# A change to a kernel

A Trainium2 kernel in Tile. Each change is traced through the code before it is run; then its result is given, and at the end why.

## The inputs

From the reference program:

~~~python
D_MODEL = 1024
BATCH = 1
SEQ = 2048
DEPTH = 1
GLA_HEADS = 4
GLA_DV = 96
GLA_DK = 48
GLA_QK = GLA_HEADS * GLA_DK
GLA_WIDTH = GLA_HEADS * GLA_DV
GLA_RANK = 16
GLA_TAU = 16.0
GLA_CHUNK = 64
DSA_HEADS = 4
DSA_HEAD_DIM = 64
DSA_WIDTH = DSA_HEADS * DSA_HEAD_DIM
DSA_IDX_HEADS = 8
DSA_IDX_DIM = 32
DSA_TOPK = 256
DSA_QBLOCK = 128
S5_GROUPS = 24
S5_GROUP_CH = 16
S5_STATE = 64
S5_WIDTH = S5_GROUPS * S5_GROUP_CH
D_MIX = GLA_WIDTH + DSA_WIDTH + S5_WIDTH
IN_SIZES = (GLA_QK, GLA_QK, GLA_WIDTH, GLA_RANK, GLA_WIDTH,
            DSA_WIDTH, DSA_WIDTH, DSA_WIDTH, DSA_IDX_HEADS * DSA_IDX_DIM, DSA_IDX_DIM, DSA_IDX_HEADS,
            S5_WIDTH)
D_IN = 2616
MOE_GROUPS = 4
MOE_EXPERTS_PER_GROUP = 8
MOE_EXPERTS = MOE_GROUPS * MOE_EXPERTS_PER_GROUP
MOE_TOPK = 2
MOE_HIDDEN = 512
MOE_BLOCK = 128
RMS_EPS = 1e-6
kernel_name = 'hybrid_gla_dsa_s5_hier_moe_block'
~~~

The reference program's inputs, by name, type and shape:

~~~text
x: float32 [1, 2048, 1024]
c: float32 [1, 1024]
ada_w: float32 [1, 1024, 6144]
ada_b: float32 [1, 6144]
norm1_g: float32 [1, 1024]
w_in: float32 [1, 1024, 2616]
gla_gate_w: float32 [1, 16, 192]
gla_gate_b: float32 [1, 192]
gla_norm_g: float32 [1, 96]
dsa_norm_g: float32 [1, 256]
s5_a_re: float32 [1, 24, 64]
s5_a_im: float32 [1, 24, 64]
s5_log_step: float32 [1, 24]
s5_b_re: float32 [1, 24, 64, 16]
s5_b_im: float32 [1, 24, 64, 16]
s5_c_re: float32 [1, 24, 16, 64]
s5_c_im: float32 [1, 24, 16, 64]
s5_d: float32 [1, 24, 16]
s5_glu_w: float32 [1, 384, 384]
s5_glu_b: float32 [1, 384]
s5_norm_g: float32 [1, 384]
w_out: float32 [1, 1024, 1024]
norm2_g: float32 [1, 1024]
router_grp_w: float32 [1, 1024, 4]
router_grp_b: float32 [1, 4]
router_exp_w: float32 [1, 1024, 32]
router_exp_b: float32 [1, 32]
exp_w_gate: float32 [1, 32, 1024, 512]
exp_w_up: float32 [1, 32, 1024, 512]
exp_w_down: float32 [1, 32, 512, 1024]
final_norm_g: float32 [1024]
~~~

## The kernel

This version passes the check below. Parts that the changes do not touch are left out, as marked.

~~~python
import math
from itertools import chain, islice
from statistics import NormalDist
from contextlib import ExitStack
import concourse.bass as bass
import concourse.tile as tile
from concourse import mybir
F32 = mybir.dt.float32
F32R = mybir.dt.float32r
BF = mybir.dt.bfloat16
I32 = mybir.dt.int32
U32 = mybir.dt.uint32
AF = mybir.ActivationFunctionType
OP = mybir.AluOpType
AX = mybir.AxisListType.X
PSUM = bass.MemoryType.PSUM
DRAM = bass.MemoryType.DRAM
P = 128
T = 2048
# ... lines 20 to 32 left out
def body(tc, x, c, ada_w, ada_b, norm1_g, w_in, gla_gate_w, gla_gate_b, gla_norm_g, dsa_norm_g,
# ... lines 34 to 39 left out
    V, S, G, TE = nc.vector, nc.scalar, nc.gpsimd, nc.tensor
    con = es.enter_context(tc.tile_pool(name="con", bufs=1))
    dr = es.enter_context(tc.tile_pool(name="dr", bufs=1, space=DRAM))
    def rsqrt_(pool, ms, n, tag, rows=P, eng=None):
# ... lines 44 to 46 left out
        t_ = pool.tile([P, n], F32, name="rs_t", tag=tag + "_t")
        sh, y, t, ms = sh[:rows], y_[:rows], t_[:rows], ms[:rows]
        V.tensor_scalar(sh, ms.bitcast(I32), 1, None, op0=OP.logical_shift_right)
# ... lines 50 to 57 left out
    G.iota(jmp, pattern=[[1, P]], base=0, channel_multiplier=-1)
    ident = con.tile([P, P], F32, name="ident")
    V.tensor_scalar(ident, jmp, 0.0, None, op0=OP.is_equal)
# ... lines 61 to 71 left out
    S.activation(th, cc, AF.Tanh, scale=0.5)
    V.scalar_tensor_tensor(cc, th, 1.0, cc, op0=OP.add, op1=OP.mult)
    sc = con.tile([P, KD], F32, name="sc")
    V.tensor_scalar(sc, cc, 0.5, None, op0=OP.mult)
# ... lines 76 to 95 left out
    def modulate_sum(u, pool):
        cs = slice(2 * D + u * 256, 2 * D + u * 256 + 256)
# ... lines 98 to 125 left out
    def split(dst_hi, dst_lo, src):
        S.activation(dst_hi, src, AF.Copy)
        V.tensor_sub(dst_lo, src, dst_hi.bitcast(F32))
    def mm3(ps, st, mv, k, last, first=0, **kw):
        TE.matmul(ps, st[0], mv[0], start=(k == first), stop=False, **kw)
        TE.matmul(ps, st[0], mv[1], start=False, stop=False, **kw)
        TE.matmul(ps, st[1], mv[0], start=False, stop=(k == last), **kw)
    def load_split(stage, dst, segs, n, off=0, tag="wstage", bufs=2, eng=None):
        kn = KD * P // max(n, P) // (2 if n % P else 1)
        kn = 1 << (kn.bit_length() - 1)
        for k0 in range(0, KD, kn):
            w = stage.tile([P, KD * P], F32, name="wstage", tag=tag, bufs=bufs)[:, 0:kn * n].rearrange(
                "p (k c) -> p k c", k=kn)
            for src, c0 in segs:
                nc.sync.dma_start(w[:, :, c0:c0 + src.shape[2]], src[:, k0:k0 + kn])
            d = [z[:, k0:k0 + kn, off:off + n] for z in dst]
            S.activation(d[0], w, AF.Copy)
# ... lines 143 to 146 left out
    def tok_weights(job, w2, stage, **kw):
        off, segs = 0, []
        for src, n, _, _ in job:
            segs.append((wsrc[:, :, src:src + n], off))
# ... lines 151 to 159 left out
    def tok_store(job, b, pool, ps):
        ot = pool.tile([P, 512], F32, name="ot", bufs=2)
        off = 0
        for _, n, dst, c0 in job:
            o, p_ = ot[:, off:off + n], ps[:, off:off + n]
            if dst is r_d:
                S.activation(o, p_, AF.Tanh, scale=0.5)
                V.scalar_tensor_tensor(o, o, 1.0, p_, op0=OP.add, op1=OP.mult)
            else:
                S.activation(o, p_, AF.Copy)
            nc.sync.dma_start(dst[b * P:(b + 1) * P, c0:c0 + n], o)
# ... lines 171 to 176 left out
    G.iota(iota8, pattern=[[1, 8]], base=0, channel_multiplier=0, allow_small_or_imprecise_dtypes=True)
# ... lines 178 to 186 left out
    G.iota(eps, pattern=[[1, T]], base=0, channel_multiplier=0, allow_small_or_imprecise_dtypes=True)
# ... lines 188 to 192 left out
    def scores(b, iqs, i):
        nk = (b + 1) * P
        sb = ts_.tile([P, T], F32, name="sb", bufs=2)
        for g0 in range(0, nk, GS * 512):
            gl = min(GS * 512, nk - g0)
            gs = slice(g0, g0 + gl)
            for h in range(8):
# ... lines 200 to 205 left out
                S.activation(rl[:, :gl], pi[:, :gl], AF.Relu, scale=iwa[:, b, h:h + 1])
# ... lines 207 to 210 left out
        for fn, acc in ((AF.Square, ssq), (AF.Copy, smu)):
# ... lines 212 to 253 left out
    def prep(ch):
# ... lines 255 to 269 left out
        for k0 in range(0, KD, 4):
            ht = s1.tile([P, KD * P], F32, name="ht", tag="ht").rearrange("p (k c) -> p k c", c=C1)
            for k in range(k0, k0 + 4):
# ... lines 273 to 275 left out
                S.activation(ht[:, k - k0], pt, AF.Identity, scale=gain[:, k:k + 1], bias=modc[:, 0, k:k + 1])
# ... lines 277 to 283 left out
        for m in (2, 0, 1):
# ... lines 285 to 290 left out
            if m < 2:
                qh = s1.tile([P, 2, C1], F32R, name="qh", bufs=1)
                split(qh[:, 0], qh[:, 1], pp)
                for h in range(0, 4, 2):
# ... lines 295 to 298 left out
                    if h:
                        S.activation(iqs[:, m * 4 + h:m * 4 + h + 2], pq, AF.Copy)
                    else:
                        V.tensor_copy(iqs[:, m * 4 + h:m * 4 + h + 2], pq)
            else:
# ... lines 304 to 309 left out
                S.activation(lr, pp[32:48], AF.Copy)
# ... lines 311 to 316 left out
                S.activation(iwa[:, ch * 2:ch * 2 + 2], pw, AF.Abs, scale=1.0 / 16.0)
                S.activation(iws[:, ch * 2:ch * 2 + 2], pw, AF.Sign)
                yield
    def tok1(ch):
        xh, xl, _ = st_[ch]
        for i in range(2):
            cs = slice(i * P, (i + 1) * P)
# ... lines 324 to 359 left out
    sc_ = scx.enter_context(tc.tile_pool(name="s5c", bufs=1))
# ... lines 361 to 375 left out
    def sweep2(job, last=False):
# ... lines 377 to 384 left out
        else:
# ... lines 386 to 388 left out
            for k0 in range(0, KD, 2):
                for j in range(2):
                    S.activation(wv[j][:, k0:k0 + 2, :, 48:], zz[:, k0:k0 + 2], AF.Copy)
# ... lines 392 to 395 left out
                S.activation(d[0], w, AF.Copy)
                (G, V)[k0 // 2 % 2].tensor_sub(d[1], w, d[0].bitcast(F32))
        for ch in range(T // C1):
# ... lines 399 to 403 left out
            if feat:
                ft = fp.tile([P, 4, C1], F32, name="ft", bufs=2)
                pps = [fpp.tile([P, 2, C1], F32, name="pp", bufs=PPB) for m in range(2)]
                for z in range(2):
                    for m in range(4):
                        for k in range(z * 4, z * 4 + 4):
                            mm3(pps[m // 2][:, m % 2], [w[:, k, m * P:(m + 1) * P] for w in w2],
                                (xx[0][z][:, k % 4], xx[1][z][:, k % 4]), k, KD - 1, -1 if m % 2 else 0,
                                skip_group_check=True)
                        if m % 2:
                            if z:
                                S.activation(ft[:, m - 1:m + 1], pps[m // 2], AF.Copy)
                            yield
                nc.sync.dma_start(job[1][:, :, t0:t0 + C1].rearrange("m p t -> p m t"), ft)
            else:
                N = sum(n for _, n, _, _ in job)
                pjs = [fpp.tile([P, 512], F32, name="pj", bufs=PJB)[:, :N] for i in range(2)]
                for z in range(2):
                    for i in range(2):
                        cs = slice(i * P, (i + 1) * P)
# ... lines 424 to 441 left out
    def gates():
        with tc.tile_pool(name="gg", bufs=1, side="right") as gg, \
                tc.tile_pool(name="ggp", bufs=2, space=PSUM, side="right") as ggp:
# ... lines 445 to 457 left out
            for t0 in range(0, T, H2):
                lr = gg.tile([16, H2], F32, name="lr")
                nc.sync.dma_start(lr, lr_d[:, t0:t0 + H2])
                for p_ in range(2):
                    ta = gg.tile([P, H2], F32, name="ta")
                    tm = gg.tile([P, H2], F32, name="tm")
                    for c0 in range(0, H2, CH):
                        cs = slice(c0, c0 + CH)
                        pg = ggp.tile([P, CH], F32, name="pg")
                        TE.matmul(pg, wg[:, 2 * p_:2 * p_ + 2].rearrange("r h d -> r (h d)"), lr[:, cs], start=True,
                                  stop=True)
                        S.activation(ta[:, cs], pg, AF.Abs, bias=gb2[:, p_:p_ + 1])
                        V.tensor_scalar(tm[:, cs], pg, gb2[:, p_:p_ + 1], 0.0, op0=OP.add, op1=OP.min)
                    S.activation(ta, ta, AF.Exp, scale=-1.0)
                    S.activation(ta, ta, AF.Ln, bias=1.0)
                    V.tensor_sub(tm, tm, ta)
                    for c0 in range(0, H2, CH):
                        cs = slice(c0, c0 + CH)
                        V.tensor_tensor_scan(ta[:, cs], rst, tm[:, cs], 0.0, op0=OP.mult, op1=OP.add)
                    nc.sync.dma_start(bc_d[p_, :, t0:t0 + H2], ta)
                    yield
    LC, NG, GC, NS = 8, 24, 16, 64
    NCK = T // LC
    GB = 6
# ... lines 482 to 485 left out
    pa, pb = [sc_.tile([P, LC + 1, NG], F32, name=n_) for n_ in ("pa", "pb")]
    par, pbr = [sc_.tile([P, LC, NG], F32, name=n_) for n_ in ("par", "pbr")]
    epw = sc_.tile([P, 8, 2, NG], F32, name="epw")
# ... lines 489 to 493 left out
    def params():
        with tc.tile_pool(name="s5a", bufs=1, side="right") as s5, \
                tc.tile_pool(name="s5ap", bufs=1, space=PSUM, side="right") as s5p:
            def s24(nm):
                return s5.tile([NG, NS], F32, name=nm, tag="n_" + nm, bufs=1)
# ... lines 499 to 501 left out
            dt = s5.tile([NG, 1], F32, name="dt", bufs=1)
            nc.sync.dma_start(dt, s5_log_step[0].rearrange("(g o) -> g o", o=1))
            def exp_(o, v, shape):
                n_, r_, w_ = [s5.tile(shape, F32, name=f"ex{j}", tag=f"ex{j}_{shape[1]}", bufs=1) for j in range(3)]
                e_ = s5.tile(shape, I32, name="exi", tag=f"exi_{shape[1]}", bufs=1)
                V.tensor_scalar(n_, v, 1.0 / math.log(2.0), None, op0=OP.mult)
                V.tensor_scalar(n_, n_, -126.0, 127.0, op0=OP.max, op1=OP.min)
                V.tensor_scalar(n_, n_, 12582912.0, None, op0=OP.add)
                V.tensor_scalar(n_, n_, -12582912.0, None, op0=OP.add)
                V.scalar_tensor_tensor(r_, n_, -0.693359375, v, op0=OP.mult, op1=OP.add)
                V.scalar_tensor_tensor(r_, n_, 0.693359375 - math.log(2.0), r_, op0=OP.mult, op1=OP.add)
                V.tensor_scalar(r_, r_, -1.0, 1.0, op0=OP.max, op1=OP.min)
                V.tensor_scalar(w_, r_, 1.0 / 5040, None, op0=OP.mult)
                for c_k in (720, 120, 24, 6, 2, 1):
                    V.scalar_tensor_tensor(w_, w_, 1.0 / c_k, r_, op0=OP.add, op1=OP.mult)
                V.tensor_scalar(n_, n_, 127.0, None, op0=OP.add)
                V.tensor_copy(e_, n_)
                V.tensor_scalar(e_, e_, 23, None, op0=OP.logical_shift_left)
                V.scalar_tensor_tensor(o, w_, 1.0, e_.bitcast(F32), op0=OP.add, op1=OP.mult)
            exp_(dt, dt, [NG, 1])
            x1, x2, q, z, den, t1 = s24("x1"), s24("x2"), s24("q"), s24("z"), s24("den"), s24("t1")
            nat = s5.tile([NG, 7, 2, NS], F32, name="nat", bufs=1)
            V.tensor_scalar(x1, ar, dt, None, op0=OP.mult)
            V.tensor_scalar(x2, ai, dt, None, op0=OP.mult)
            def sincos(ang, mul):
# ... lines 527 to 535 left out
                S.activation(co, z, AF.Sin, scale=0.5)
# ... lines 537 to 572 left out
            t2 = s5.tile([P, NG], F32, name="t2", bufs=1)
# ... lines 574 to 584 left out
            t5 = s5.tile([P, 2, NG], F32, name="t5", bufs=1)
            V.tensor_copy(epw[:, 0], prm[:, 5:7])
            for j in range(8):
                if j:
                    V.tensor_mul(t5, epw[:, j - 1], epw[:, j - 1])
                    V.tensor_sub(epw[:, j, 0], t5[:, 0], t5[:, 1])
                    V.scalar_tensor_tensor(epw[:, j, 1], epw[:, j - 1, 0], 2.0, epw[:, j - 1, 1], op0=OP.mult,
                                           op1=OP.mult)
                V.tensor_mul(t5, epw[:, j], epw[:, j])
                V.tensor_add(t2, t5[:, 0], t5[:, 1])
                V.tensor_scalar(t2, t2, -0.5, 1.5, op0=OP.mult, op1=OP.add)
                V.tensor_mul(epw[:, j, 0], epw[:, j, 0], t2)
                V.tensor_mul(epw[:, j, 1], epw[:, j, 1], t2)
# ... lines 598 to 600 left out
            cn = s5.tile([P, 3, 2, P], F32, name="cn", bufs=1)
# ... lines 602 to 612 left out
            R0, R1 = [s5.tile([P, NG, GC], F32, name=f"br{j}", bufs=1) for j in range(2)]
# ... lines 614 to 620 left out
            t3 = s5.tile([P, NG, GC], F32, name="t3", bufs=1)
# ... lines 622 to 637 left out
    G.iota(iota32, pattern=[[1, NE]], base=0, channel_multiplier=0, allow_small_or_imprecise_dtypes=True)
    tokc = con.tile([P, NB], F32, name="tokc")
    G.iota(tokc, pattern=[[P, NB]], base=0, channel_multiplier=1, allow_small_or_imprecise_dtypes=True)
    tab0 = []
    def empty_lists():
        with tc.tile_pool(name="ini", bufs=1, side="right") as ini:
# ... lines 644 to 671 left out
        G.iota(cl, pattern=[[P, n_b]], base=b0 * P + 1, channel_multiplier=1, allow_small_or_imprecise_dtypes=True)
# ... lines 673 to 680 left out
        V.scalar_tensor_tensor(hb, sd, 7.0, mu, op0=OP.mult, op1=OP.add)
# ... lines 682 to 745 left out
            V.max(tops[:, n], pen[:, :nk])
            yield
        if act:
            wa, la = w[:, 0:act], lo[:, 0:act]
            for j, d in ((0, cnt), (1, dn)):
                V.scalar_tensor_tensor(d[:, 0:act], la, -1.0, tops[:, 0:act, j], op0=OP.mult, op1=OP.is_equal)
            V.scalar_tensor_tensor(wa, cnt[:, 0:act], 0.5, wa, op0=OP.mult, op1=OP.add)
        V.tensor_scalar(f, w, -1.0, None, op0=OP.add)
        for n, b in enumerate(blks):
            j8 = tk.tile([P, 8], F32, name="j8", bufs=2)
            V.scalar_tensor_tensor(j8, iota8, w[:, n:n + 1], tops[:, n], op0=OP.is_equal, op1=OP.mult,
                                   accum_out=ntau[:, n:n + 1])
            V.scalar_tensor_tensor(j8, iota8, f[:, n:n + 1], tops[:, n], op0=OP.is_equal, op1=OP.mult,
                                   accum_out=pv[:, n:n + 1])
        V.tensor_tensor(up, ntau, pv, op=OP.is_equal)
        V.scalar_tensor_tensor(up, w, 0.5, up, op0=OP.is_gt, op1=OP.mult)
        if act:
            V.tensor_max(up[:, 0:act], up[:, 0:act], dn[:, 0:act])
        fb_ = fail[:, b0:b0 + n_b]
        V.scalar_tensor_tensor(fb_, w, 7.5, up, op0=OP.is_gt, op1=OP.max)
        V.scalar_tensor_tensor(fb_, w, -0.5, fb_, op0=OP.is_lt, op1=OP.max)
        V.tensor_scalar(ntau, ntau, -1.0, None, op0=OP.mult)
        for n, b in enumerate(blks):
            nk = (b + 1) * P
            mk = pn.tile([P, T], BF, name="mk", bufs=2)
            V.tensor_scalar(mk[:, :nk], scr[b], ntau[:, n:n + 1], -BIG, op0=OP.is_lt, op1=OP.mult)
            nc.sync.dma_start(mask_d[b, :, :nk], mk[:, :nk])
            yield
    SDN, TBN = 30, 10
    GP = (2, 4, 6, 8, 10)
    SELS = ((range(2, 16), 9, -20, 0),)
    side = [chain(gates(), params(), empty_lists())]
    weave((sweeps, 96 - SWA), (side[0], SDN), *[(select(list(z), a_, i), 21 + e) for i, (z, a_, e, _) in enumerate(SELS)])
    p2x.close()
    pnx = ExitStack()
    pn = pnx.enter_context(tc.tile_pool(name="pn", bufs=2, side="right"))
    MSK = [(masks(list(z), a_, i, pn), 2 * len(z)) for i, (z, a_, e, _) in enumerate(SELS)]
    RJ, TGI = (), ()
    SPT, SPU, SPY, TGT, TGY = 1, 2, 1, 't', 'y'
    s5x = ExitStack()
    s5 = s5x.enter_context(tc.tile_pool(name="s5", bufs=2))
    s5p = s5x.enter_context(tc.tile_pool(name="s5p", bufs=1, space=PSUM))
    ud = u_d.rearrange("(h n i) c -> n h i c", h=2, i=LC)
    yd = y_d.rearrange("(h n i) c -> n h i c", h=2, i=LC)
    tb_ = {}
    def s5_tables(gb):
        gs = slice(gb * GB, (gb + 1) * GB)
        gc = slice(gb * GB * GC, (gb + 1) * GB * GC)
        un = s5.tile([P, 2, GB, LC, GC], F32, name="un")
        for h in range(2):
            u0 = s5.tile([P, LC, GB * GC], F32, name="u0", bufs=1)
            nc.sync.dma_start(u0, ud[:, h, :, gc])
            S.activation(un[:, h].rearrange("p g j c -> p j g c"),
                         u0.rearrange("p j (g c) -> p j g c", g=GB), AF.Copy)
        yield
        va, vb, za, zb = [s5.tile([P, GB, LC, GC], F32, name=f"{n_}", bufs=1 if n_ < "w" else 2)
                          for n_ in ("va", "vb", "za", "zb")]
        def over(v):
            return v[:, gs][:, :, None, :].to_broadcast([P, GB, LC, GC])
        def pows(v, k0):
            return v[:, k0:k0 + LC, gs].rearrange("p k g -> p g k")[:, :, :, None].to_broadcast([P, GB, LC, GC])
        def powers(dst, f0, w0, f1, w1, k0, sub):
            E_ = G if any(dst is z for z in TG) else V
            t4 = s5.tile([P, GB, LC, GC], F32, name="t4g" if E_ is G else "t4v", bufs=1)
            E_.tensor_tensor(dst, over(f0), pows(w0, k0), op=OP.mult)
            E_.tensor_tensor(t4, over(f1), pows(w1, k0), op=OP.mult)
            (E_.tensor_sub if sub else E_.tensor_add)(dst, dst, t4)
        TG = [(va, vb, za, zb)[z] for z in TGI]
        powers(va, B0, par, B1, pbr, 0, False)
        yield
        powers(vb, B0, pbr, B1, par, 0, True)
        yield
        powers(za, X0, pa, X1, pb, 1, True)
        yield
        powers(zb, X1, pa, X0, pb, 1, False)
        yield
        ct = s5.tile([P, GB, NCK], F32, name="ct")
        st = s5.tile([P, GB, NCK], F32, name="st")
        V.memset(ct[:, :, 0:1], 1.0)
        V.memset(st[:, :, 0:1], 0.0)
        for j in range(8):
            m = 1 << j
            ec, es_ = bc(epw[:, j, 0, gs], m), bc(epw[:, j, 1, gs], m)
            tmp = s5.tile([P, GB, NCK // 2], F32, name="tmp", bufs=1)
            E_ = G if j in RJ else V
            E_.tensor_mul(ct[:, :, m:2 * m], ct[:, :, 0:m], ec)
            E_.tensor_mul(tmp[:, :, 0:m], st[:, :, 0:m], es_)
            E_.tensor_sub(ct[:, :, m:2 * m], ct[:, :, m:2 * m], tmp[:, :, 0:m])
            E_.tensor_mul(st[:, :, m:2 * m], st[:, :, 0:m], ec)
            E_.tensor_mul(tmp[:, :, 0:m], ct[:, :, 0:m], es_)
            E_.tensor_add(st[:, :, m:2 * m], st[:, :, m:2 * m], tmp[:, :, 0:m])
            yield
        win = s5.tile([P, GB, 2, P], F32, name="win")
        for g in range(0, GB, 2):
            pt = s5p.tile([P, 2, 2, P], F32, name="pvt", tag=TGT, bufs=SPT)
            for e in range(2):
                TE.transpose(pt[:, e, 0], va[:, g + e].rearrange("p s c -> p (s c)"), ident)
                TE.transpose(pt[:, e, 1], vb[:, g + e].rearrange("p s c -> p (s c)"), ident)
            S.activation(win[:, g:g + 2], pt, AF.Copy)
            yield
        kt = s5.tile([P, GB, GC], F32, name="kt", bufs=1)
        pk = s5p.tile([P, GB, GC], F32, name="pk", tag=TGT, bufs=SPT)
        for g in range(GB):
            TE.matmul(pk[:, g], va[:, g].rearrange("p s c -> p (s c)"), X0[:, gb * GB + g], start=True, stop=True)
        for g in range(GB):
            V.scalar_tensor_tensor(kt[:, g], ident[:, P - GC:], dcol[:, gb * GB + g:gb * GB + g + 1], pk[:, g],
                                   op0=OP.mult, op1=OP.add)
        yield
        mk_ = s5.tile([P, GB, LC, GC], F32, name="mk_")
        for i in range(0, LC, 4):
            pm = s5p.tile([P, 4, GB, GC], F32, name="pm", tag=TGT, bufs=SPT)
            for e in range(4):
                TE.matmul(pm[:, e], shf[:, i + e], kt, start=True, stop=True)
            S.activation(mk_[:, :, i:i + 4], pm.rearrange("p i g c -> p g i c"), AF.Copy)
            yield
        tb_[gb] = (un, za, zb, ct, st, win, mk_)
    weave(*MSK, (s5_tables(0), TBN))
    pnx.close()
    tkx.close()
    if stop == "topk":
        for b in range(2, NB):
            nc.sync.dma_start(dbg["mask"][b, :, :(b + 1) * P], mask_d[b, :, :(b + 1) * P])
        nc.sync.dma_start(dbg["fail"], fail)
        es.close()
        return
    if stop == "s2":
        for nm, t_ in (("u", u_d), ("v", v_d), ("r", r_d), ("dv", dv_d), ("gqk", gqk_d), ("dqk", dqk_d)):
            nc.sync.dma_start(dbg[nm], t_)
        es.close()
        return
    with tc.tile_pool(name="fb", bufs=1) as fb, tc.tile_pool(name="fbp", bufs=1, space=PSUM) as fbp:
        pf = fbp.tile([P, NB], F32, name="pf")
        TE.matmul(pf, ones, fail, start=True, stop=True)
        fl = fb.tile([P, NB + 1], F32, name="fl")
        V.tensor_scalar(fl[:, 0:NB], pf, 0.5, None, op0=OP.is_gt)
        V.tensor_reduce(fl[:, NB:NB + 1], fl[:, 0:NB], op=OP.max, axis=AX)
        fi = fb.tile([P, NB + 1], I32, name="fi")
        V.tensor_copy(fi, fl)
        _, (nf,) = nc.values_load_multi_w_load_instructions(fi[0:1, NB:NB + 1], min_val=0, max_val=1)
        with tc.For_i(0, nf, 1):
            for b in range(2, NB):
                nk = (b + 1) * P
                _, (fv,) = nc.values_load_multi_w_load_instructions(fi[0:1, b:b + 1], min_val=0, max_val=1)
                with tc.If(fv > 0):
                    sa = fb.tile([P, T], F32, name="sa")
                    sb_ = fb.tile([P, T], F32, name="sb_")
                    nc.sync.dma_start(sa[:, :nk], score_d[b, :, :nk])
                    cur, oth = sa, sb_
                    for _r in range(TOPK // 8):
                        t8 = fb.tile([P, 8], F32, name="t8")
                        V.max(t8, cur[:, :nk])
                        V.match_replace(out=oth[:, :nk], in_to_replace=t8, in_values=cur[:, :nk], imm_value=-3.0e38)
                        cur, oth = oth, cur
                    mk = fb.tile([P, T], BF, name="mkf")
                    V.tensor_scalar(mk[:, :nk], cur[:, :nk], -2.0e38, -BIG, op0=OP.is_gt, op1=OP.mult)
                    nc.sync.dma_start(mask_d[b, :, :nk], mk[:, :nk])
    RB = 4
    RLAST = {3: 4, 7: 4, 11: 4, 14: 3, 15: 1}
    DATA = mybir.DependencyInfo(mybir.DependencyClass.Sync, mybir.DependencyReason.DATA)
    ORDER = mybir.DependencyInfo(mybir.DependencyClass.NoSync, mybir.DependencyReason.DATA)
    con2 = es.enter_context(tc.tile_pool(name="con2", bufs=1, side="right"))
    gt2r = con2.tile([P, D], F32, name="gt2r")
    cum = con2.tile([P, RB + 1, NE], F32, name="cum")
    V.memset(cum[:, 0], 0.0)
    tri = con2.tile([P, P], F32, name="tri")
    V.tensor_scalar(tri, jmp, 0.0, None, op0=OP.is_gt)
    mixT_d = dr.tile([NB, P, 8, P], F32, name="mixT_d")
    gax = ExitStack()
    gac = gax.enter_context(tc.tile_pool(name="gac", bufs=1, side="right"))
    ga = gax.enter_context(tc.tile_pool(name="ga", bufs=2, side="right"))
    gap = gax.enter_context(tc.tile_pool(name="gap", bufs=1, space=PSUM, side="right"))
    gcol = gac.tile([P, 3], F32, name="gcol")
    with nc.allow_non_contiguous_dma(reason="few numbers"):
        for h, k, p0, n, o in ((0, 0, 0, 96, 0), (1, 0, 96, 32, 0), (1, 1, 0, 64, 32), (2, 1, 64, 64, 0),
                               (2, 2, 0, 32, 64), (3, 2, 32, 96, 0)):
            nc.sync.dma_start(gcol[p0:p0 + n, k:k + 1], gla_norm_g[0, o:o + n].rearrange("(d o) -> d o", o=1))
    V.tensor_scalar(gcol, gcol, 0.5, None, op0=OP.mult)
    am = gac.tile([P, P], F32, name="am")
    V.tensor_scalar(am, jmp, 0.0, None, op0=OP.is_ge)
    V.memset(am[0:64, 64:], 0.0)
    Sb = [[gac.tile([P, 2, 96], F32, name=f"S{p_}{j}") for j in range(2)] for p_ in range(2)]
    for p_ in range(2):
        for j in range(2):
            V.memset(Sb[p_][j], 0.0)
    def gla_prep(ch):
        t0 = ch * C1
        o = Ctx()
        o.gq = ga.tile([P, 4, C1], F32, name="gq")
        nc.sync.dma_start(o.gq, gqk_d[:, :, t0:t0 + C1].rearrange("m p t -> p m t"))
        o.enb = ga.tile([P, 2, C1], F32, name="enb")
        nc.sync.dma_start(o.enb, bc_d[:, :, t0:t0 + C1].rearrange("m p t -> p m t"))
        o.vt = ga.tile([P, 2, 384], F32, name="vt")
        nc.sync.dma_start(o.vt, v_d[t0:t0 + C1].rearrange("(b p) c -> p b c", p=P))
        o.rt = ga.tile([P, 2, 384], F32, name="rt")
        nc.sync.dma_start(o.rt, r_d[t0:t0 + C1].rearrange("(b p) c -> p b c", p=P))
        o.eb, o.kd = [ga.tile([P, 2, C1], F32, name=n_) for n_ in ("eb", "kd")]
        S.activation(o.eb, o.enb, AF.Exp, scale=1.0 / 16.0)
        S.activation(o.enb, o.enb, AF.Exp, scale=-1.0 / 16.0)
        o.qd, o.ki = o.gq[:, 0:2], o.gq[:, 2:4]
        V.scalar_tensor_tensor(o.qd, o.qd, 48.0 ** -0.5, o.eb, op0=OP.mult, op1=OP.mult)
        V.tensor_mul(o.ki, o.ki, o.enb)
        V.tensor_mul(o.kd.rearrange("p m (n c) -> p m n c", c=64), o.ki.rearrange("p m (n c) -> p m n c", c=64),
                     o.eb[:, :, 63::64][:, :, :, None].to_broadcast([P, 2, 4, 64]))
        o.og = ga.tile([P, 2, 384], F32, name="og")
        o.ss = ga.tile([P, 2, 4], F32, name="ss")
        return o
    def gla_block(o, i):
        bs = slice(i * P, (i + 1) * P)
        pt = gap.tile([P, 2, P], F32, name="pt", tag="a", bufs=2)
        for p_ in range(2):
            TE.transpose(pt[:, p_], o.kd[:, p_, bs], ident)
        kt = ga.tile([P, 2, P], F32, name="kt")
        S.activation(kt, pt, AF.Copy)
        yield
        at = ga.tile([P, 2, 2, P], F32, name="at")
        for e in range(2):
            pa_ = gap.tile([P, 2, P], F32, name="pa_", bufs=1)
            hs = slice(e * 64, e * 64 + 48)
            for p_ in range(2):
                TE.matmul(pa_[:, p_], o.ki[hs, p_, bs], o.qd[hs, p_, bs], start=True, stop=True)
            V.tensor_mul(at[:, e], pa_, am[:, None, :].to_broadcast([P, 2, P]))
        yield
        po = gap.tile([P, 384], F32, name="po", bufs=1)
        for h in range(4):
            TE.matmul(po[:, h * 96:(h + 1) * 96], at[:, h % 2, h // 2], o.vt[:, i, h * 96:(h + 1) * 96],
                      start=(h == 0), stop=False, skip_group_check=True)
        for j in range(2):
            js = slice(j * 64, (j + 1) * 64)
            for p_ in range(2):
                cur, nxt = Sb[p_][j], Sb[p_][1 - j]
                TE.matmul(po[js, p_ * 192:(p_ + 1) * 192], o.qd[:, p_, i * P + j * 64:i * P + j * 64 + 64],
                          cur.rearrange("p h c -> p (h c)"), start=False, stop=True, skip_group_check=True)
                pu = gap.tile([P, 192], F32, name="pu", tag="a", bufs=2)
                TE.matmul(pu, kt[js, p_], o.vt[js, i, p_ * 192:(p_ + 1) * 192], start=True, stop=True)
                for h in range(2):
                    hs = slice(h * 64, (h + 1) * 64)
                    V.scalar_tensor_tensor(nxt[hs, h], cur[hs, h],
                                           o.eb[hs, p_, i * P + j * 64 + 63:i * P + j * 64 + 64],
                                           pu[hs, h * 96:(h + 1) * 96], op0=OP.mult, op1=OP.add)
            yield
        S.activation(o.og[:, i], po, AF.Copy)
        sq = ga.tile([P, 384], F32, name="sq")
        S.activation(sq, o.og[:, i], AF.Square)
        V.tensor_reduce(o.ss[:, i], sq.rearrange("p (h c) -> p h c", h=4), op=OP.add, axis=AX)
        V.tensor_mul(o.rt[:, i], o.rt[:, i], o.og[:, i])
    def gla_tail(o, ch):
        t0 = ch * C1
        ssf = o.ss.rearrange("p i h -> p (i h)")
        V.tensor_scalar(ssf, ssf, 1.0 / 96, EPS, op0=OP.mult, op1=OP.add)
        rs = rsqrt_(ga, ssf, 8, "rs8")
        for i in range(2):
            r4 = o.rt[:, i].rearrange("p (h c) -> p h c", h=4)
            V.tensor_mul(r4, r4, rs[:, i * 4:i * 4 + 4][:, :, None].to_broadcast([P, 4, 96]))
        mt = ga.tile([P, 2, 3, P], F32, name="mt", bufs=1)
        for k in range(3):
            pt = gap.tile([P, C1], F32, name="ptk", tag="a", bufs=2)
            for i in range(2):
                TE.transpose(pt[:, i * P:(i + 1) * P], o.rt[:, i, k * P:(k + 1) * P], ident)
            S.activation(mt[:, :, k], pt.rearrange("p (b t) -> p b t", b=2), AF.Copy, scale=gcol[:, k:k + 1])
        nc.sync.dma_start(mixT_d[ch * 2:ch * 2 + 2, :, 0:3].rearrange("b p k t -> p b k t"), mt)
    def gla_steps():
        NC_ = T // C1
        cur_, prv_ = gla_prep(0), None
        yield
        for ch in range(NC_):
            nxt_ = gla_prep(ch + 1) if ch + 1 < NC_ else None
            yield
            yield from gla_block(cur_, 0)
            if ch:
                gla_tail(prv_, ch - 1)
                yield
            yield from gla_block(cur_, 1)
            prv_, cur_ = cur_, nxt_
        gla_tail(prv_, NC_ - 1)
    gla = gla_steps()
    GL0, GL2, GL1, GLR_ = 4, 2, 3, 50
    with tc.tile_pool(name="s5s", bufs=2) as s5s:
        NS_ = 2
        ab_, yo_ = {}, {}
        def s5_states(t):
            gb, g0 = t * NS_ // GB, t * NS_ % GB
            un, za, zb, ct, st, win, mk_ = tb_[gb]
            ut, xa, xb, gt = [s5s.tile([P, NS_, NCK], F32, name=z, bufs=n)
                              for z, n in (("ut", SAH + 1), ("xa", 2), ("xb", 1), ("gt", 2))]
            p1 = s5s.tile([P, 2, NS_, NCK], F32, name="p1", bufs=SAH + 1)
            ab_[t] = (ut, p1)
            ss_ = slice(g0, g0 + NS_)
            pu = s5p.tile([P, NS_, 2, P], F32, name="pu", tag="u", bufs=SPU)
            for n in range(NS_):
                for h in range(2):
                    TE.transpose(pu[:, n, h], un[:, h, g0 + n].rearrange("p j c -> p (j c)"), ident)
            S.activation(ut, pu.rearrange("p n h c -> p n (h c)"), AF.Copy)
            yield
            for n in range(NS_):
                px = s5p.tile([P, 2, NCK], F32, name="px", tag="u", bufs=SPU)
                for j in range(2):
                    TE.matmul(px[:, j], win[:, g0 + n, j], ut[:, n], start=True, stop=True)
                V.tensor_mul(xa[:, n], px[:, 0], ct[:, g0 + n])
                V.tensor_mul(xb[:, n], px[:, 1], st[:, g0 + n])
                yield
            V.tensor_add(xa, xa, xb)
            for n in range(NS_):
                gg = gb * GB + g0 + n
                V.tensor_tensor_scan(gt[:, n], prm[:, 4, gg:gg + 1].to_broadcast([P, NCK]), xa[:, n], 0.0,
                                     op0=OP.mult, op1=OP.add)
            yield
            V.memset(p1[:, :, :, 0:1], 0.0)
            V.tensor_mul(p1[:, 0, :, 1:], gt[:, :, :NCK - 1], ct[:, ss_, :NCK - 1])
            V.scalar_tensor_tensor(p1[:, 1, :, 1:], gt[:, :, :NCK - 1], -1.0, st[:, ss_, :NCK - 1], op0=OP.mult,
                                   op1=OP.mult)
            yield
        def s5_outputs(t):
            gb, g0 = t * NS_ // GB, t * NS_ % GB
            un, za, zb, ct, st, win, mk_ = tb_[gb]
            ut, p1 = ab_.pop(t)
            if g0 == 0:
                yo_[gb] = s5s.tile([P, 2, LC, GB * GC], F32, name="yo", bufs=1)
            yo = yo_[gb]
            py = s5p.tile([P, NS_, 2, P], F32, name="py", tag=TGY, bufs=SPY)
            for n in range(NS_):
                g = g0 + n
                for h in range(2):
                    hs = slice(h * P, (h + 1) * P)
                    TE.matmul(py[:, n, h], ut[:, n, hs], mk_[:, g].rearrange("p s c -> p (s c)"), start=True,
                              stop=False)
                    TE.matmul(py[:, n, h], p1[:, 0, n, hs], za[:, g].rearrange("p s c -> p (s c)"), start=False,
                              stop=False)
                    TE.matmul(py[:, n, h], p1[:, 1, n, hs], zb[:, g].rearrange("p s c -> p (s c)"), start=False,
                              stop=True)
                yield
            for h in range(2):
                S.activation(yo[:, h, :, g0 * GC:(g0 + NS_) * GC].rearrange("p i (g c) -> p g i c", c=GC),
                             py[:, :, h].rearrange("p g (i c) -> p g i c", c=GC), AF.Copy)
            yield
            if g0 + NS_ == GB:
                for h in range(2):
                    nc.sync.dma_start(yd[:, h, :, gb * GB * GC:(gb + 1) * GB * GC], yo[:, h])
# ... lines 1083 to 1088 left out
        NT, NB_ = NG // NS_, GB // NS_
# ... lines 1090 to 1098 left out
    if stop == "s5":
# ... lines 1100 to 1115 left out
    def glu():
        for q4 in range(NB // 4):
# ... lines 1118 to 1121 left out
            for i in range(4):
# ... lines 1123 to 1125 left out
                S.activation(sq, sq, AF.Tanh, scale=math.sqrt(2.0 / math.pi) * 0.044715)
# ... lines 1127 to 1131 left out
                S.activation(yt, pt, AF.Copy)
# ... lines 1133 to 1136 left out
                S.activation(sq, sq, AF.Tanh, scale=0.5)
# ... lines 1138 to 1145 left out
            for k in range(3):
# ... lines 1147 to 1149 left out
                S.activation(mt[:, :, k], pt.rearrange("p (b t) -> p b t", b=4), AF.Copy, scale=ngc[:, k:k + 1])
# ... lines 1151 to 1174 left out
    dst = dsx.enter_context(tc.tile_pool(name="dst", bufs=1))
    def keys(ch, dst, kw):
        cs = slice(ch * CH, (ch + 1) * CH)
        kd = dst.tile([P, 2, 2, CH], F32, name="kd", **kw)
# ... lines 1179 to 1182 left out
        for p_ in range(2):
            S.activation(KH[:, p_ * 2:p_ * 2 + 2, cs], kd[:, :, p_], AF.Copy)
            for e in range(2):
                hs = slice(e * 64, (e + 1) * 64)
                KE.tensor_sub(KL[hs, p_, cs], kd[hs, e, p_], KH[hs, p_ * 2 + e, cs].bitcast(F32))
            yield
        vr = dst.tile([P, 4, HS, 64], F32, name="vr", padded_shape=[P, 8, HS, 64] if kw else None, **kw)
        nc.sync.dma_start(vr, dv_d[cs].rearrange("(b p) (h d) -> p b h d", p=P, h=HS))
        for b in range(4):
            S.activation(vv[:, ch * 4 + b, :, 0], vr[:, b], AF.Copy)
            KE.tensor_sub(vv[:, ch * 4 + b, :, 1], vr[:, b], vv[:, ch * 4 + b, :, 0].bitcast(F32))
        yield
    weave((glu_, GUN - GU1), (gla, GAN - GA1), (chain(*[keys(ch, dst, {}) for ch in range(KC0)]), 3 * KC0))
# ... lines 1196 to 1205 left out
    def route(b0, n, pps):
        pool = con2
        bs = slice(b0, b0 + n)
# ... lines 1209 to 1214 left out
        ls = slice(b0 % (2 * RB), b0 % (2 * RB) + n)
# ... lines 1216 to 1219 left out
        V.tensor_reduce(gm, g4, op=OP.max, axis=AX)
        V.tensor_sub(t4, g4, bc(gm, 4))
        V.tensor_scalar(o4, t4, 0.0, None, op0=OP.is_equal)
        S.activation(t4, t4, AF.Exp)
        V.tensor_reduce(gp, t4, op=OP.add, axis=AX)
# ... lines 1225 to 1227 left out
        V.tensor_reduce(gi, o4, op=OP.min, axis=AX)
        V.tensor_scalar(gi, gi, 9.0, None, op0=OP.add)
# ... lines 1230 to 1242 left out
        V.tensor_scalar(w1, d1, 1.0, None, op0=OP.add)
# ... lines 1244 to 1248 left out
        V.tensor_tensor(O1, i32b, bc(e1, NE), op=OP.is_equal)
        V.tensor_tensor(O2, i32b, bc(e2, NE), op=OP.is_equal)
# ... lines 1251 to 1255 left out
        TE.matmul(pq, tri, M2, start=True, stop=False)
# ... lines 1257 to 1259 left out
        V.tensor_reduce(q1, pre, op=OP.add, axis=AX)
        V.tensor_mul(pre, pq, O2)
        V.tensor_reduce(q2, pre, op=OP.add, axis=AX)
        for s_, (ea, eb_, qa, qb, wa) in enumerate(((e1, e2, q1, q2, w1), (e2, e1, q2, q1, w2))):
# ... lines 1264 to 1271 left out
            for i in range(n):
                st = G.indirect_dma_start(out=tab_d, out_offset=bass.IndirectOffsetOnAxis(ap=ix[:, i, 0:1], axis=0),
                                          in_=pay[:, i], in_offset=None)
                for o in scat:
                    tc.declare_no_dep(st.ins, o.ins, reason="other rows of the lists")
                for o in tab0:
                    tc.add_manual_dep(st.ins, o.ins.name, DATA, reason="after the empty lists")
                scat.append(st)
    CAPR = [240] + [208] * 3 + [192] * 2 + [176] * 3 + [160] * 2 + [152, 148, 144, 140, 136, 132, 132] + [128] * 2 + [124] + [120] * 3 + [116, 112, 108, 104, 104, 100, 92, 88]
    CAP = [CAPR[15 - p // 2] if p % 2 == 0 else CAPR[16 + p // 2] for p in range(NE)]
# ... lines 1282 to 1286 left out
    HPREP, HTAIL, MKB, PSB, POB, PTB, PVD = 1, 1, 4, 3, 1, 3, 1
# ... lines 1288 to 1296 left out
    with tc.tile_pool(name="da", bufs=2) as da, tc.tile_pool(name="dp", bufs=1, space=PSUM) as dp:
        QDB = 1
        MU0, MUD, KAH = 0.5, 1., 1
        work = 0
        def dsa_prep(b0):
            nks = [(b0 + 1) * P, (b0 + 2) * P]
            mks = []
            qd = da.tile([P, 2, 2, 2 * P], F32, name="qd", bufs=QDB)
            for z in range(2):
                for e in range(2):
                    nc.sync.dma_start(qd[z * 64:(z + 1) * 64, e],
# ... lines 1308 to 1310 left out
            S.activation(qh, qd, AF.Copy)
            for e in range(2):
                h_, l_ = slice(e * 64, (e + 1) * 64), slice((1 - e) * 64, (2 - e) * 64)
                S.activation(Q[h_, e], qd[h_, e], AF.Copy)
                G.tensor_sub(Q[l_, e], qd[l_, e], qh[l_, e].bitcast(F32))
# ... lines 1316 to 1326 left out
        def dsa_tail(b0, onf):
# ... lines 1328 to 1332 left out
            for k in range(2):
                S.activation(mt[:, :, k], pt[:, k], AF.Copy, scale=dgc[:, k:k + 1])
# ... lines 1335 to 1337 left out
        def dsa_scores(b0, h):
# ... lines 1339 to 1342 left out
            e, p_ = h % 2, h // 2
            for i in range(2):
                nk = nks[i]
                q_, qz_ = [z[:, e, p_, i * P:(i + 1) * P] for z in (Q, Qz)]
# ... lines 1347 to 1350 left out
                for n, s0 in enumerate(range(0, nk, 512)):
# ... lines 1352 to 1354 left out
                    TE.matmul(ps[:, :sl], qz_, KL[:, p_, s0:s0 + sl], start=False, stop=True)
                    V.tensor_tensor_reduce(out=pr[:, s0:s0 + sl], in0=ps[:, :sl], in1=mks[i][:, s0:s0 + sl],
                                           op0=OP.add, op1=OP.max, scale=1.0, scalar=-3.0e38,
                                           accum_out=mx[:, n:n + 1])
                    if n == nn - 1:
# ... lines 1360 to 1362 left out
                        S.activation(pr[:, :nk], pr[:, :nk], AF.Exp, bias=mx[:, 0:1], scale=0.125,
                                     accum_out=part[b0][:, i, h:h + 1])
                    yield
        def dsa_values(b0, h, pf):
            po = dp.tile([P, 2, P], F32, name="po", bufs=POB)
            def pv(k0, ph, pl):
                for k in range(2):
                    kt = k0 + k
                    i0 = max(0, kt - b0)
                    st = vv[:, kt, h].rearrange("p z d -> p (z d)")
                    TE.matmul(po[:, i0:], st, ph[:, k, i0:], start=(kt == 0), stop=False, skip_group_check=True)
                    TE.matmul(po[:, i0:], st, pl[:, k, i0:], start=False, stop=(kt == b0 + 1),
                              skip_group_check=True)
            todo = []
            for k0 in range(0, b0 + 2, 2):
# ... lines 1378 to 1384 left out
                if k0 == b0:
                    for k in range(2):
                        S.activation(ph[:, k, k:], pt[:, k, k:], AF.Copy)
                        V.tensor_sub(pl[:, k, k:], pt[:, k, k:], ph[:, k, k:].bitcast(F32))
                else:
                    S.activation(ph, pt, AF.Copy)
# ... lines 1391 to 1398 left out
            S.activation(oT, po, AF.Copy)
# ... lines 1400 to 1403 left out
        for n, (b0, h) in enumerate(jobs):
# ... lines 1405 to 1431 left out
            if h < HS - 1:
                continue
            sm = part[b0]
            V.reciprocal(sm, sm)
            on = da.tile([P, 2, HS, 64], F32, name="on")
# ... lines 1437 to 1459 left out
    with tc.tile_pool(name="a2c", bufs=1) as ac, tc.tile_pool(name="a2", bufs=2) as a2, \
            tc.tile_pool(name="a2p", bufs=1, space=PSUM) as ap_:
        wo = [ac.tile([P, KD, D], F32R, name=f"wo{j}") for j in range(2)]
        def out_load(b):
# ... lines 1464 to 1469 left out
            S.activation(mh, mf, AF.Copy)
            G.tensor_sub(ml, mf, mh.bitcast(F32))
            return mh, ml, xb
        nxt = out_load(0)
        for k in range(NWP, KD):
            wo_row(a2, k, tag="x1" if k % 2 else "xn")
        for k in range(KD):
            S.activation(wo[0][:, k], wor[k], AF.Copy)
# ... lines 1478 to 1504 left out
        def out_tail(b, x1, rs):
            hT = a2.tile([P, KD, P], F32, name="hT", bufs=1)
            for k0 in range(0, KD, 4):
# ... lines 1508 to 1510 left out
                S.activation(hT[:, k0:k0 + 4], pt, AF.Copy)
# ... lines 1512 to 1519 left out
        for b in range(NB):
            nk = (b + 1) * P
            mh, ml, xb = nxt
            if b + 1 < NB:
                nxt = out_load(b + 1)
            x1 = a2.tile([P, D], F32, name="x1")
            tail = out_tail(*prev) if prev is not None else iter(())
            for c in range(2):
                cs = slice(c * 512, (c + 1) * 512)
# ... lines 1529 to 1562 left out
    with tc.tile_pool(name="rkp", bufs=1, space=PSUM) as rkp:
# ... lines 1564 to 1569 left out
        tA, tB, oh = [rk.tile([NE, NE], F32, name=n_) for n_ in ("tA", "tB", "oh")]
# ... lines 1571 to 1584 left out
        V.scalar_tensor_tensor(tA, oh, 1.0, capr, op0=OP.mult, op1=OP.mult, accum_out=rc[:, 1:2])
# ... lines 1586 to 1594 left out
        TE.matmul(p4, oh, cc2, start=True, stop=True)
# ... lines 1596 to 1598 left out
        V.scalar_tensor_tensor(tA, capr, 1.0, i32, op0=OP.mult, op1=OP.mult, accum_out=cpc)
# ... lines 1600 to 1609 left out
        V.tensor_scalar(rid, rid, 32.0, None, op0=OP.add)
# ... lines 1611 to 1617 left out
        V.tensor_reduce(an, p5, op=OP.max, axis=AX)
# ... lines 1619 to 1629 left out
    for t_ in xgt + partt:
        G.memset(t_, 0.0)
    for t_ in sxt:
        G.memset(t_, 1.0)
# ... lines 1634 to 1641 left out
    def lists(pool, pl, nr, key, nm=""):
# ... lines 1643 to 1649 left out
        for dst, tab in ((o_, rkr), (f_, cpr)):
            V.tensor_mul(q_, oh, tab[:, None, :].to_broadcast(sh))
            V.tensor_reduce(dst.rearrange("p n j -> p (n j)"), q_, op=OP.add, axis=AX)
        V.tensor_tensor(f_, f_, pl[:, :, :, 2], op=OP.is_le)
        V.scalar_tensor_tensor(o_, f_, 32.0, o_, op0=OP.mult, op1=OP.add)
        V.tensor_tensor(o_, o_, key, op=OP.is_lt)
# ... lines 1656 to 1670 left out
    def transpose(C, st, odd):
        n, nb, pl, ix, xgs = st
# ... lines 1673 to 1677 left out
        def part(j, k0):
            js = slice(j * n, j * n + n)
# ... lines 1680 to 1682 left out
            if few:
                S.activation(xT[:, k0:k0 + 4], pt[:, :, :n], AF.Copy)
                return
            S.activation(xT[:, k0:k0 + 4, 0, js], pt[:, :, :n], AF.Copy)
            return V.tensor_sub(xT[:, k0:k0 + 4, 1, js], pt[:, :, :n], xT[:, k0:k0 + 4, 0, js].bitcast(F32))
# ... lines 1688 to 1693 left out
    def weights(e, q0, after=()):
        pcs = []
        for q in range(q0, q0 + 2):
            src = (exp_w_gate, exp_w_up)[q % 2] if q < 4 else exp_w_down
            kn, cw = (4, 256) if q < 4 else (2, 512)
            c0 = (q // 2 if q < 4 else q - 4) * cw
            for i in range(2):
                k0 = i * kn
                w = mx_.tile([P, kn, cw], F32, name="wraw", tag="wraw", bufs=WRB)
                nc.sync.dma_start(w, src[0, bass.ds(e, 1), k0 * P:(k0 + kn) * P, c0:c0 + cw].rearrange(
# ... lines 1704 to 1706 left out
                p0 = S.activation(wh, w, AF.Copy)
# ... lines 1708 to 1712 left out
    def weights_raw(e):
        pcs = []
        for i in range(KD // 2):
            for src in (exp_w_gate, exp_w_up):
                w = mx_.tile([P, 2, 512], F32, name="wraw", tag="wraw", bufs=WRB)
                nc.sync.dma_start(w, src[0, bass.ds(e, 1), 2 * i * P:(2 * i + 2) * P].rearrange(
# ... lines 1719 to 1721 left out
    def gate_up_few(C, xT, wp):
# ... lines 1723 to 1732 left out
        def rest():
# ... lines 1734 to 1736 left out
            S.activation(hid[:, 0], pt[:, :, :C], AF.Copy)
            return V.tensor_sub(hid[:, 1], pt[:, :, :C], hid[:, 0].bitcast(F32))
        return [hid[:, :, 0:2], hid[:, :, 2:4]], rest
    def gate_up(C, xT, wp, c):
# ... lines 1741 to 1743 left out
        for a in range(2):
            pgs = [mps_.tile([P, 2, C], F32, name=f"pg{m}", tag=f"pg{m}", bufs=2, padded_shape=[P, 2, 256])
                   for m in range(2)]
            for i in range(2):
                wh, wl = wp[a * 2 + i]
                for m in range(2):
                    ws = slice(m * P, m * P + P)
                    for k in range(4):
                        TE.matmul(pgs[m], wh[:, k, ws], xT[:, i * 4 + k], start=(i + k == 0), stop=False,
                                  skip_group_check=True)
                        TE.matmul(pgs[m][:, 0], wl[:, k, ws], xT[:, i * 4 + k, 0], start=False,
                                  stop=(i + k == 4), skip_group_check=True)
            ga_ = mx_.tile([P, 2, C], F32, name="ga_", tag="ga_", bufs=2, padded_shape=[P, 2, 256])
            for m in range(2):
                ev = (S.activation(ga_[:, m], pgs[m][:, 1], AF.Copy),
# ... lines 1759 to 1764 left out
        S.activation(hid[:, 0], gas[0], AF.Copy)
        return hid, V.tensor_sub(hid[:, 1], gas[0], hid[:, 0].bitcast(F32))
    def down(st, hid, wp):
        n, nb, pl, ix, xgs = st
        ys = [mx_.tile([P, D], F32, name="y", bufs=YB) for j in range(nb)]
        for c in range(2):
            cs = slice(c * 512, (c + 1) * 512)
            for j in range(nb):
                js = slice(j * n, j * n + n)
                pd = mps_.tile([P, 512], F32, name="pd", bufs=2)
                for k in range(4):
                    w = [z[:, k % 2] for z in wp[c * 2 + k // 2]]
                    mm3(pd[:n], [hid[k // 2][:, z, k % 2, js] for z in range(2)], w, k, 3)
                V.scalar_tensor_tensor(ys[j][:n, cs], pd[:n], pl[:n, j, 3:4], gt2r[:n, cs], op0=OP.mult, op1=OP.mult)
        return ys
    def partial(st):
        n, nb, pl, ix, xgs = st
# ... lines 1782 to 1789 left out
    def add(st, ys, parts, *after):
        n, nb, pl, ix, xgs = st
# ... lines 1792 to 1801 left out
    def finish(st, ys, parts, rs):
        n, nb, pl, ix, xgs = st
# ... lines 1804 to 1807 left out
    es_, sts, pls = [], [], []
# ... lines 1809 to 1814 left out
    for t_ in plt:
        G.memset(t_, 0.0)
    def load(r):
        es_.append(nc.sync.value_load(ordi[0:1, r:r + 1], min_val=0, max_val=NE - 1))
        for (r0, r1), t_ in zip(LB, plt):
            if r0 <= r < r1:
                load_list(t_[:, r - r0], es_[r] * T, CAP[r])
    def index(i):
        (r0, r1), t_ = LB[i], plt[i]
        ix = lists(mo, t_, r1 - r0, iota32[:, r0:r1, None].to_broadcast([P, r1 - r0, 2]), str(i))
        pls.extend([(t_, ix, r0)] * (r1 - r0))
    es_.append(nc.sync.value_load(ordi[0:1, 0:1], min_val=0, max_val=NE - 1))
    w0 = weights(es_[0], 0)
    es_.clear()
# ... lines 1829 to 1837 left out
    for r in range(NE + 1):
        after = xl = None
        if r < NE:
            few = CAP[r] <= P
            if few:
                hs, rest = gate_up_few(CAP[r], xT, weights_raw(es_[r]))
            else:
                wp = weights(es_[r], 0, last if CAP[r - 1] <= P else ()) if r else w0
                hs, rest = [gate_up(CAP[r], xT, wp, 0)[0]], lambda: None
# ... lines 1847 to 1863 left out
        if r:
            ys = down(sts[r - 1], hid, weights(es_[r - 1], 4))
        if r < NE:
# ... lines 1867 to 1873 left out
            if not few:
                h1, after = gate_up(CAP[r], xT, weights(es_[r], 2), 1)
                hs.append(h1)
            xT = xTn
            hid = hs
# ... lines 1879 to 1882 left out
    with tc.For_i(0, na, 1) as it:
# ... lines 1884 to 1886 left out
        with tc.If(fv > 0):
# ... lines 1888 to 1897 left out
            st = gather(P, pl[:, 0], ix[:, :, 0])
            xT, todo = transpose(P, st, 1)
# ... lines 1900 to 1903 left out
            parts = partial(st)
            ys = down(st, hid, weights(e, 4))
            finish(st, ys, parts, add(st, ys, parts))
# ... lines 1907 to 1930 left out
~~~

## The check

Each version is built for the chip and then run in the instruction-level simulator with its race detector on. The run must end, and the outputs must be finite and agree with the reference within bounds. A version can fail by a data race, a semaphore race, a deadlock, NaN or inf, wrong values, a read of memory that it has not written, or a refusal by the build. The simulator fills memory that was never written with NaN and refuses most reads of bytes that still belong to an earlier tile. Tile gives a tile its slot at its first write; tiles of one tag take their slots in the order in which the code first writes them, while other ready work may be reordered; a deadlock over slots is found when the kernel is built. The race detector takes semaphore waits and drains, with what follows from them, as order. Queue order serves between TensorE's matmuls and transposes, except in the row-tile case below; on another engine it does not order a compute instruction's write after an earlier compute instruction's read, whatever the distance. It also counts as data races, when nothing orders them, two engines on one PSUM bank and 32-partition quadrant, reads included; two matmuls from different row tiles of one tiling mode into one bank and quadrant; and two Pool instructions in which different Q7 cores both read or both write the same 16 partitions, the cores being counted from each operand's start partition. A wait on an engine's compute instruction covers its earlier compute instructions. Most reads of SBUF or PSUM bytes last written under another tensor's name are refused, padding included.

## Change 1, to the kernel above

~~~diff
--- before.py
+++ after.py
@@ -923,7 +923,7 @@
     am = gac.tile([P, P], F32, name="am")
     V.tensor_scalar(am, jmp, 0.0, None, op0=OP.is_ge)
     V.memset(am[0:64, 64:], 0.0)
-    Sb = [[gac.tile([P, 2, 96], F32, name=f"S{p_}{j}") for j in range(2)] for p_ in range(2)]
+    Sb = [[gac.tile([P, 96], F32, name=f"S{p_}{j}") for j in range(2)] for p_ in range(2)]
     for p_ in range(2):
         for j in range(2):
             V.memset(Sb[p_][j], 0.0)
@@ -973,15 +973,14 @@
             js = slice(j * 64, (j + 1) * 64)
             for p_ in range(2):
                 cur, nxt = Sb[p_][j], Sb[p_][1 - j]
-                TE.matmul(po[js, p_ * 192:(p_ + 1) * 192], o.qd[:, p_, i * P + j * 64:i * P + j * 64 + 64],
-                          cur.rearrange("p h c -> p (h c)"), start=False, stop=True, skip_group_check=True)
-                pu = gap.tile([P, 192], F32, name="pu", tag="a", bufs=2)
-                TE.matmul(pu, kt[js, p_], o.vt[js, i, p_ * 192:(p_ + 1) * 192], start=True, stop=True)
+                pu = gap.tile([P, 96], F32, name="pu", tag="a", bufs=2)
                 for h in range(2):
-                    hs = slice(h * 64, (h + 1) * 64)
-                    V.scalar_tensor_tensor(nxt[hs, h], cur[hs, h],
-                                           o.eb[hs, p_, i * P + j * 64 + 63:i * P + j * 64 + 64],
-                                           pu[hs, h * 96:(h + 1) * 96], op0=OP.mult, op1=OP.add)
+                    hs, vs = slice(h * 64, (h + 1) * 64), slice(p_ * 192 + h * 96, p_ * 192 + (h + 1) * 96)
+                    TE.matmul(po[js, vs], o.qd[hs, p_, i * P + j * 64:i * P + j * 64 + 64], cur[hs], start=False,
+                              stop=True, skip_group_check=True)
+                    TE.matmul(pu[hs], kt[js, p_, hs], o.vt[js, i, vs], start=True, stop=True)
+                V.scalar_tensor_tensor(nxt, cur, o.eb[:, p_, i * P + j * 64 + 63:i * P + j * 64 + 64], pu,
+                                       op0=OP.mult, op1=OP.add)
             yield
         S.activation(o.og[:, i], po, AF.Copy)
         sq = ga.tile([P, 384], F32, name="sq")
~~~

### Trace

1. The diff, hunk by hunk.
- Hunk 1: the four `Sb` state tiles in SBUF pool `gac` shrink from `[P, 2, 96]` to `[P, 96]`.
- Hunk 2a: one `po` matmul per (j, p_) with 128 contraction rows and 192 columns becomes two, each with 64 rows (`hs`) and 96 columns (`vs`), into PSUM tile `po` (`bufs=1`).
- Hunk 2b: `pu` (tag "a", `bufs=2`) shrinks to `[P, 96]` and is written by two matmuls into `pu[hs]`, interleaved with the `po` matmuls.
- Hunk 2c: two half-partition `scalar_tensor_tensor` become one over 128 partitions.

2. State tiles. `V.memset(Sb[p_][j], 0.0)` still covers each whole tile under its own name. The old layout was block-diagonal: `nxt[hs, h]` was written and the other block stayed zero. The new layout keeps head h in partitions `h*64..h*64+63`, columns 0..95. Trip j=0 reads `Sb[p_][0]` and writes `Sb[p_][1]`; j=1 does the reverse. The first read meets memset data, and later reads meet a full-tile write. Space only shrinks.

3. Arithmetic of the `po` update. The old product summed `o.qd` over 128 rows against the block-diagonal state, so columns of head h saw only rows `hs`. The new product contracts rows `hs` directly. For p_=0: `vs` is 0:96 and 96:192. For p_=1: 192:288 and 288:384. These match the old ranges 0:192 and 192:384. Shapes: stationary `[64, 64]`, moving `cur[hs]` `[64, 96]`, output `po[js, vs]` `[64, 96]`. Both inputs start at partition `h*64`, so the row position agrees. The values are the same.

4. Written-bits of `po`. Is accumulation preserved? `start=(h == 0)` on the first of the four `at` matmuls clears the bank's bits on all four quadrants, and those four writes set columns 0..383. The new matmuls have `start=False` and add where the bits are set. `po` holds 384 × 4 = 1536 bytes, inside one 2 KiB bank. The `start=True` of `pu` falls in a different tile, hence a different bank, and leaves `po`'s bits alone.

5. Arithmetic and bits of `pu`. `kt[js, p_, hs]` is `[64, 64]`, `o.vt[js, i, vs]` is `[64, 96]`, and `pu[hs]` is `[64, 96]`. This equals the old block `pu[hs, h*96:(h+1)*96]`. The h=0 write covers quadrants 0-1 and the h=1 write quadrants 2-3. The Trainium skill, "PSUM — Partial Sum Buffer", states that a first matmul clears bits, not data, and only in the quadrants it writes. All 128 × 96 elements are written before the vector read.

6. Row tiles of the `pu` pair. Both matmuls of one `pu` read rows `js`, so they share a row tile and differ only in column tile and quadrant. Across j, each `pu` is a new tile, and reuse of a tag "a" slot waits on the release of the earlier tile, which follows its vector read. That wait is a real semaphore order.

7. The merged vector instruction. Inputs are `cur` (SBUF), a `[128, 1]` pointer scalar from `o.eb` (SBUF) and `pu` (one PSUM tensor). All start at partition 0, and the output is fp32 in SBUF. It is legal. Its neighbours on VectorE are the other p_'s update, on other tiles. The write to `nxt` after TensorE's earlier read of it crosses engines and is tracked through the tile.

8. Tile positions of the new `po` matmuls. The Trainium skill, "TensorE: Matmul & The Clock Gate", states that the row comes from the inputs' start partition and the column from the output's start partition. First trip, ch=0, i=0, j=0, p_=0, in program order:
- M1: `po[0:64, 0:96]`, rows 0..63, tile (0, 0), 64×64, quadrants 0-1.
- M2: `pu[0:64]`, rows 0..63, tile (0, 0).
- M3: `po[0:64, 96:192]`, rows 64..127, tile (64, 0), 64×64, quadrants 0-1.
- M4: `pu[64:128]`, rows 0..63, tile (0, 64).
M1 and M3 have the same tiling mode, different row tiles, and the same bank and quadrants.

9. Does the check count M1 and M3 as a race? It counts two matmuls from different row tiles of one tiling mode into one bank and quadrant, and queue order does not serve across row tiles. The Trainium skill, "PSUM — Partial Sum Buffer", warns that guarding goes by bank and quadrant, not by address, so the disjoint columns 0:96 and 96:192 give no protection. Before the change these writes used all 128 rows, a single row tile. The passing code avoids the same pairing in the `pa_` loop by allocating a fresh tile inside `for e in range(2)`, one per row tile.

10. Does any wait put M3 after M1's completion? Tile gives two TensorE instructions queue order only; M1 and M3 write one tile from one engine. An indirect chain needs a wait on an instruction that itself follows M1's completion.
- M3 reads `o.qd[64:128]` and `cur[64:128]`, produced by the `gla_prep` scaling and the memset, the same instructions that feed M1. Neither follows M1.
- M2 may wait for a tag "a" slot. That wait is on the reader of an earlier tile: on this trip, `S.activation(kt, pt, AF.Copy)` or a free slot. The copy precedes M1 in the dataflow and does not depend on it.
- M2 also waits on `kt` and `o.vt`, both produced earlier.
- No `yield` lies between M1 and M3; the `yield` comes after the p_ loop.
- The vector update comes after M4 and cannot order M3.
If the scheduler swapped M1 and M3, the reverse pair has the same inputs and no chain either. The pair is unordered.

11. Middle and last trips. At ch=3, i=1, j=1, p_=1 the outputs are `po[64:128, 192:288]` from tile (0, 64) and `po[64:128, 288:384]` from tile (64, 64), quadrants 2-3. Both read `Sb[1][1]`, written by the single vector update of j=0, which precedes both and separates neither. The last chunk repeats this. The conflict stands on every (j, p_) of every block.

12. Slots and build. Tag "a" keeps the order `pt`, four `pu` per block, and `ptk` in the tail, with two slots. Each `pu` is released by its vector read, which needs only M2, M4, `cur` and `o.eb`. No cycle forms. Output starts 0 and 64 and row starts 0 and 64 are legal positions. The definition of `weave` is left out. No printed line gives the build a reason to refuse.

13. Weighing. Values, written-bits, initialisation, operand legality and slots all close in steps 2 to 7 and 12. One fault remains: the h=0 and h=1 matmuls into `po[js, vs]` come from row tiles 0 and 64 of the 64×64 mode and land in one bank and quadrant pair with no wait between them. It arises in the first GLA block, and nothing printed orders it on any trip. The forecast is a PSUM bank conflict reported as a data race, before any output is compared.

Verdict before the run: it fails with a data race (chance of passing: 7 in 100).

### Result

The version failed with a data race.

~~~text
PsumBankConflict: PSUM bank conflict (core 0): PE WRITE(po_8579) and the earlier PE WRITE(po_8579) both use PSUM bank 7, partitions 0-31, and nothing orders them: the earlier instruction is PE instruction #3168 and engine PE is only synchronized with PE instructions through #3163. PSUM collision: two Tensor Engine matmuls from different row tiles (stationary operands at SBUF partitions 0 and 64, tiling mode 64x64) write the same PSUM bank quadrant (partitions 0-63 and 0-63) without ordering. The PE array runs different row tiles of one tiling mode concurrently; on trn2 this is NRT error 1004 (PSUM_COLLISION) at 4 or more fp32 columns per matmul and silently wrong sums at 1-2 columns.
Prior Instruction I-8585 :  PE Matmult out=[dt.float32@po_8579_set:[[384, 64], [1, 96]]] in=[dt.float32@S00_8520_set:[[96, 64], [1, 96]], dt.float32@gq_8531_set:[[1024, 64], [1, 64]]] start_tensor_calc=False stop_tensor_calc=True tile_size=(64, 64) tile_position=(0, 0) 
Current Instruction I-8587 :  PE Matmult out=[dt.float32@po_8579_set+96:[[384, 64], [1, 96]]] in=[dt.float32@S00_8520_set+6144:[[96, 64], [1, 96]], dt.float32@gq_8531_set+65536:[[1024, 64], [1, 64]]] start_tensor_calc=False stop_tensor_calc=True tile_size=(64, 64) tile_position=(64, 0) 
~~~

## Trying a fix

Step 9 found this fault: I-8585 and I-8587 are its M1 and M3, at tile_position (0, 0) and (64, 0), both in `po_8579`, bank 7. PE's synchronization through #3163 stops short of #3168. Each row tile needs its own PSUM bank.

~~~diff
--- before.py
+++ after.py
@@ -960,5 +960,5 @@
         at = ga.tile([P, 2, 2, P], F32, name="at")
         for e in range(2):
-            pa_ = gap.tile([P, 2, P], F32, name="pa_", bufs=1)
+            pa_ = gap.tile([P, 2, P], F32, name="pa_", tag="b", bufs=1)
             hs = slice(e * 64, e * 64 + 48)
             for p_ in range(2):
@@ -966,8 +966,8 @@
             V.tensor_mul(at[:, e], pa_, am[:, None, :].to_broadcast([P, 2, P]))
         yield
-        po = gap.tile([P, 384], F32, name="po", bufs=1)
+        po = [gap.tile([P, 2, 96], F32, name=f"po{e}", tag=("po", "b")[e], bufs=1) for e in range(2)]
         for h in range(4):
-            TE.matmul(po[:, h * 96:(h + 1) * 96], at[:, h % 2, h // 2], o.vt[:, i, h * 96:(h + 1) * 96],
-                      start=(h == 0), stop=False, skip_group_check=True)
+            TE.matmul(po[h % 2][:, h // 2], at[:, h % 2, h // 2], o.vt[:, i, h * 96:(h + 1) * 96],
+                      start=(h < 2), stop=False, skip_group_check=True)
         for j in range(2):
             js = slice(j * 64, (j + 1) * 64)
@@ -977,5 +977,5 @@
                 for h in range(2):
                     hs, vs = slice(h * 64, (h + 1) * 64), slice(p_ * 192 + h * 96, p_ * 192 + (h + 1) * 96)
-                    TE.matmul(po[js, vs], o.qd[hs, p_, i * P + j * 64:i * P + j * 64 + 64], cur[hs], start=False,
+                    TE.matmul(po[h][js, p_], o.qd[hs, p_, i * P + j * 64:i * P + j * 64 + 64], cur[hs], start=False,
                               stop=True, skip_group_check=True)
                     TE.matmul(pu[hs], kt[js, p_, hs], o.vt[js, i, vs], start=True, stop=True)
@@ -983,5 +983,6 @@
                                        op0=OP.mult, op1=OP.add)
             yield
-        S.activation(o.og[:, i], po, AF.Copy)
+        for e in range(2):
+            S.activation(o.og[:, i].rearrange("p (q e c) -> p e q c", e=2, c=96)[:, e], po[e], AF.Copy)
         sq = ga.tile([P, 384], F32, name="sq")
         S.activation(sq, o.og[:, i], AF.Square)
~~~

Each `po` tile now receives its state matmuls from one row tile only. `po1` takes the `pa_` slot under tag "b", so `gap` keeps four banks: two of "a", one "b", one "po". The slot changes hands after VectorE's `at` product and ScalarE's copy, without a cycle. `start=(h < 2)` clears both banks. The remaining risks are the interleaved copy into `o.og` and a fault the first one hid, such as one in the `pu` pair; both look small. Chance of passing: 88 in 100.

The patched version passed the check.

The run confirms the cure: the state matmuls of the two row tiles no longer share a bank, and the outputs agree (not run on a chip). All of the change stays. It adds one wait: the next block's `pa_` waits for the copy of `po1`. "Each row tile needs its own PSUM bank" is too strong: a wait between the two writes would also serve. The merged vector update was not tested alone.

## Why change 1 failed

The deciding rule is in the check and in the message, and step 9 applies it: different row tiles of one tiling mode may not write one bank and quadrant without order, and TensorE's queue gives none across row tiles. Before the change each state matmul of `po` used all 128 rows, so `po` had no second row tile. A chip can be harmed: at 96 columns, writes that overlap give error 1004 by the message.

The trace in hindsight. The forecast was right. Step 8 decided it by deriving the two tile positions, and the deciding claims of steps 9 and 10 hold: the row-tile rule applies and no wait chain orders the pair. Step 9 is imprecise on `pa_`: with `bufs=1` both tiles use one slot, so the fresh tile protects by its wait for `V.tensor_mul`, not by another bank. Step 10 is wrong that the `kt` copy precedes M1 in the dataflow: M1 uses nothing made from `kt`, and the copy is only earlier in program order; that the copy does not depend on M1 is true and is what counts. Step 12 says that the vector read needs only four things, but the same instruction writes `nxt` and so also waits for the earlier reads of `nxt`, as step 7 notes; this makes no cycle. Step 12 rested on the left-out `weave`; the program built and ran to the conflict, which settles that doubt for the build. The patched version's pass bears out the arithmetic of steps 3 and 5, whose products it keeps, and the legality of the vector instruction in step 7.

To carry over. When a matmul is split into matmuls whose operands start at different partitions, derive each tile position and check whether two row tiles of one tiling mode write the same PSUM bank and quadrant. Disjoint columns and TensorE queue order do not protect such a pair; separate banks, separate quadrants or a wait do.
